# Earlier starts in a two-pass mLSTM and short-conv layer: startup DMA order, per-feature-chunk matmul waits, and staging of the next mLSTM chunk ahead of time

A Trainium2 kernel in raw Bass, reviewed for correctness before it was run.

## The reference

~~~python
import jax, jax.numpy as jnp
from jax import lax
import numpy as np
D_MODEL = 1024
BATCH = 1
SEQ = 2048
DEPTH = 1
DEC_BATCH = 8
DEC_SEQ = 4
PAST_LEN = 16384
PAGE_SIZE = 128
MIX_W = D_MODEL
MLSTM_W = MIX_W // 2
NH_M = 4
DV = MLSTM_W // NH_M
DK = DV // 2
CONV_CH = MIX_W - MLSTM_W
CONV_W = 3
D_FF = ((8 * D_MODEL + 3 * 256 - 1) // (3 * 256)) * 256
PLE_DIM = 256
CHUNK = 64
GATE_CAP = 15.0
EPS = 1e-6
PROJ_W = 2 * NH_M * DK + MLSTM_W + 2 * NH_M + MLSTM_W + 3 * CONV_CH
kernel_name = "hymba_mlstm_shortconv_decode_step"
def rmsnorm(x, g):
    xf = x.astype(jnp.float32)
    y = xf * lax.rsqrt(jnp.mean(xf * xf, axis=-1, keepdims=True) + EPS)
    return (y * g.astype(jnp.float32)).astype(x.dtype)
def mlstm_chunkwise(q, k, v, ig, lf, C0, n0, m0, chunk):
    Bn, H, S, _ = q.shape
    nc = S // chunk
    def to_chunks(a):
        a = a.reshape(a.shape[:2] + (nc, chunk) + a.shape[3:])
        return jnp.moveaxis(a, 2, 0)
    xs = tuple(to_chunks(a) for a in (q, k, v, ig, lf))
    causal = jnp.tril(jnp.ones((chunk, chunk), dtype=bool))
    def step(carry, inp):
        C, n, m = carry
        qc, kc, vc, ic, fc = inp
        b = jnp.cumsum(fc, axis=-1)
        g = b + m[..., None]
        Dm = b[..., :, None] - b[..., None, :] + ic[..., None, :]
        Dm = jnp.where(causal, Dm, -jnp.inf)
        mt = jnp.maximum(g, jnp.max(Dm, axis=-1))
        w_inter = jnp.exp(g - mt)
        s = jnp.einsum('bhtd,bhsd->bhts', qc, kc) * jnp.exp(Dm - mt[..., None])
        num = (w_inter[..., None] * jnp.einsum('bhtd,bhde->bhte', qc, C)
               + jnp.einsum('bhts,bhse->bhte', s, vc))
        den = w_inter * jnp.einsum('bhtd,bhd->bht', qc, n) + jnp.sum(s, axis=-1)
        h = num / jnp.maximum(jnp.abs(den), jnp.exp(-mt))[..., None]
        bL = b[..., -1]
        dL = bL[..., None] - b + ic
        m_new = jnp.maximum(bL + m, jnp.max(dL, axis=-1))
        a_st = jnp.exp(bL + m - m_new)
        wk = jnp.exp(dL - m_new[..., None])
        C_new = a_st[..., None, None] * C + jnp.einsum('bhs,bhsd,bhse->bhde', wk, kc, vc)
        n_new = a_st[..., None] * n + jnp.einsum('bhs,bhsd->bhd', wk, kc)
        return (C_new, n_new, m_new), h
    carry0 = (C0.astype(jnp.float32), n0.astype(jnp.float32), m0.astype(jnp.float32))
    (C, n, m), hs = lax.scan(step, carry0, xs)
    h = jnp.moveaxis(hs, 0, 2).reshape(Bn, H, S, v.shape[-1])
    return h, C, n, m
def hybrid_layer(x, pe, C0, n0, m0, conv0, chunk, g_mix, w_in, b_ig, b_fg, g_mh, conv_w, w_out,
                 g_ffn, w_gate, w_up, w_down, w_ple, g_ple, w_pg):
    Bn, S, _ = x.shape
    a = rmsnorm(x, g_mix)
    u = a @ w_in
    sizes = [NH_M * DK, NH_M * DK, MLSTM_W, NH_M, NH_M, MLSTM_W, CONV_CH, CONV_CH, CONV_CH]
    idx = [int(c) for c in np.cumsum(sizes)[:-1]]
    q, k, v, ig, fg, og, bg, cg, hc = jnp.split(u, idx, axis=-1)
    def heads(t, d):
        return t.reshape(Bn, S, NH_M, d).transpose(0, 2, 1, 3).astype(jnp.float32)
    qh = heads(q, DK) * (DK ** -0.5)
    kh = heads(k, DK)
    vh = heads(v, DV)
    igh = (GATE_CAP * jnp.tanh((ig + b_ig).astype(jnp.float32) / GATE_CAP)).transpose(0, 2, 1)
    lfh = jax.nn.log_sigmoid((fg + b_fg).astype(jnp.float32)).transpose(0, 2, 1)
    h, C, n, m = mlstm_chunkwise(qh, kh, vh, igh, lfh, C0, n0, m0, chunk)
    h = h.transpose(0, 2, 1, 3)
    h = h * lax.rsqrt(jnp.mean(h * h, axis=-1, keepdims=True) + EPS)
    h = h.reshape(Bn, S, MLSTM_W) * g_mh.astype(jnp.float32)
    h_m = (jax.nn.sigmoid(og.astype(jnp.float32)) * h).astype(x.dtype)
    z = cg * hc
    zp = jnp.concatenate([conv0.astype(z.dtype), z], axis=1)
    yconv = conv_w[0] * zp[:, 0:S]
    for j in range(1, CONV_W):
        yconv = yconv + conv_w[j] * zp[:, j:j + S]
    y_c = (bg * yconv).astype(x.dtype)
    new_conv = zp[:, S:]
    x = x + jnp.concatenate([h_m, y_c], axis=-1) @ w_out
    f = rmsnorm(x, g_ffn)
    x = x + (jax.nn.silu(f @ w_gate) * (f @ w_up)) @ w_down
    e = rmsnorm(pe @ w_ple, g_ple)
    x = x + jax.nn.sigmoid(x @ w_pg) * e
    return x, C, n, m, new_conv
def setup_inputs(seed: int = 0) -> dict:
    key = jax.random.key(seed)
    ks = jax.random.split(key, 24)
    nrm = jax.random.normal
    f32 = jnp.float32
    d = {}
    d["x_prompt"] = nrm(ks[0], (BATCH, SEQ, D_MODEL), f32)
    d["x_sample"] = nrm(ks[1], (DEC_BATCH, DEC_SEQ, D_MODEL), f32)
    d["p_prompt"] = nrm(ks[2], (DEPTH, BATCH, SEQ, PLE_DIM), f32)
    d["p_sample"] = nrm(ks[3], (DEPTH, DEC_BATCH, DEC_SEQ, PLE_DIM), f32)
    d["state_C"] = 0.5 * nrm(ks[4], (DEPTH, DEC_BATCH, NH_M, DK, DV), f32)
    d["state_n"] = 0.5 * nrm(ks[5], (DEPTH, DEC_BATCH, NH_M, DK), f32)
    d["state_m"] = 1.0 + 0.5 * nrm(ks[6], (DEPTH, DEC_BATCH, NH_M), f32)
    d["state_conv"] = nrm(ks[7], (DEPTH, DEC_BATCH, CONV_W - 1, CONV_CH), f32)
    d["g_mix"] = 1.0 + 0.02 * nrm(ks[8], (DEPTH, D_MODEL), f32)
    d["w_in"] = nrm(ks[9], (DEPTH, D_MODEL, PROJ_W), f32) * D_MODEL ** -0.5
    d["b_ig"] = 0.1 * nrm(ks[10], (DEPTH, NH_M), f32)
    d["b_fg"] = 3.0 + 0.1 * nrm(ks[11], (DEPTH, NH_M), f32)
    d["g_mh"] = 1.0 + 0.02 * nrm(ks[12], (DEPTH, MLSTM_W), f32)
    d["conv_w"] = nrm(ks[13], (DEPTH, CONV_W, CONV_CH), f32) * CONV_W ** -0.5
    d["w_out"] = nrm(ks[14], (DEPTH, MIX_W, D_MODEL), f32) * MIX_W ** -0.5
    d["g_ffn"] = 1.0 + 0.02 * nrm(ks[15], (DEPTH, D_MODEL), f32)
    d["w_gate"] = nrm(ks[16], (DEPTH, D_MODEL, D_FF), f32) * D_MODEL ** -0.5
    d["w_up"] = nrm(ks[17], (DEPTH, D_MODEL, D_FF), f32) * D_MODEL ** -0.5
    d["w_down"] = nrm(ks[18], (DEPTH, D_FF, D_MODEL), f32) * D_FF ** -0.5
    d["w_ple"] = nrm(ks[19], (DEPTH, PLE_DIM, D_MODEL), f32) * PLE_DIM ** -0.5
    d["g_ple"] = 1.0 + 0.02 * nrm(ks[20], (DEPTH, D_MODEL), f32)
    d["w_pg"] = nrm(ks[21], (DEPTH, D_MODEL, D_MODEL), f32) * D_MODEL ** -0.5
    d["g_final"] = 1.0 + 0.02 * nrm(ks[22], (D_MODEL,), f32)
    return d
def reference(x_prompt, x_sample, p_prompt, p_sample, state_C, state_n, state_m, state_conv,
              g_mix, w_in, b_ig, b_fg, g_mh, conv_w, w_out, g_ffn, w_gate, w_up, w_down,
              w_ple, g_ple, w_pg, g_final):
    xp, xs = x_prompt, x_sample
    Bp = xp.shape[0]
    Sp = xp.shape[1]
    chunk_p = min(CHUNK, Sp)
    chunk_s = xs.shape[1]
    Cp_l, np_l, mp_l, cvp_l = [], [], [], []
    Cs_l, ns_l, ms_l, cvs_l = [], [], [], []
    for i in range(DEPTH):
        w = (g_mix[i], w_in[i], b_ig[i], b_fg[i], g_mh[i], conv_w[i], w_out[i], g_ffn[i],
             w_gate[i], w_up[i], w_down[i], w_ple[i], g_ple[i], w_pg[i])
        C0 = jnp.zeros((Bp, NH_M, DK, DV), jnp.float32)
        n0 = jnp.zeros((Bp, NH_M, DK), jnp.float32)
        m0 = jnp.zeros((Bp, NH_M), jnp.float32)
        cv0 = jnp.zeros((Bp, CONV_W - 1, CONV_CH), xp.dtype)
        xp, Cp, n_p, mp, cvp = hybrid_layer(xp, p_prompt[i], C0, n0, m0, cv0, chunk_p, *w)
        xs, Cs, n_s, ms, cvs = hybrid_layer(xs, p_sample[i], state_C[i], state_n[i], state_m[i],
                                            state_conv[i], chunk_s, *w)
        Cp_l.append(Cp); np_l.append(n_p); mp_l.append(mp); cvp_l.append(cvp)
        Cs_l.append(Cs); ns_l.append(n_s); ms_l.append(ms); cvs_l.append(cvs)
    y_prompt = rmsnorm(xp, g_final)
    y_sample = rmsnorm(xs, g_final)
    C_prompt = jnp.stack(Cp_l); n_prompt = jnp.stack(np_l); m_prompt = jnp.stack(mp_l); conv_prompt = jnp.stack(cvp_l)
    C_sample = jnp.stack(Cs_l); n_sample = jnp.stack(ns_l); m_sample = jnp.stack(ms_l); conv_sample = jnp.stack(cvs_l)
    return (y_prompt, y_sample, C_prompt, n_prompt, m_prompt, conv_prompt, C_sample, n_sample, m_sample, conv_sample)
_drawn_inputs = setup_inputs
def setup_inputs(seed=0):
    import zlib
    import numpy as np
    out = dict(_drawn_inputs(seed))
    spreads = {}
    factors = {'g_mh': 8.0, 'g_ffn': 5.001, 'g_ple': 7.965, 'g_final': 2.823}
    for name, (base, spread) in spreads.items():
        noise = np.random.default_rng([zlib.crc32(name.encode()), seed]).standard_normal(out[name].shape)
        drawn = base * np.exp(spread * noise) if base else spread * noise
        out[name] = __import__('jax').numpy.asarray(drawn.astype(out[name].dtype))
    for name, factor in factors.items():
        out[name] = (out[name] * factor).astype(out[name].dtype)
    return out
~~~

## The kernel before

This version passed the check below.

Parts that the change does not touch are left out, as marked.

~~~python
from contextlib import ExitStack
import concourse.bass as bass
from concourse import mybir
ALU = mybir.AluOpType
ACT = mybir.ActivationFunctionType
F32 = mybir.dt.float32
F32R = mybir.dt.float32r
BF16 = mybir.dt.bfloat16
ds = bass.ds
P = 128
D = 1024
KC = D // P
NH, DK, DV = 4, 64, 128
PAIRS = NH // 2
DFF = 2816
FF = DFF // P
PLE = 256
GATE_CAP = 15.0
EPS = 1e-6
NB_S, NT_S = 8, 4
TS = NB_S * NT_S
TP = 1024
TM = TP + TS
NCH = TP // P
QSCALE = DK ** -0.5
NEG = -1e30
GROUP = 4
SLAB = 1024
SLABS = 8 + 1 + 16 + 8 + 2 + (5 * 12 + 6) + 8
COL_G, COL_O = 2 * NH * DK + NH * DV, 2 * NH * DK + NH * DV + 2 * NH
COL_B = COL_O + NH * DV
COL_C = COL_B + 512
COL_H = COL_C + 512
N_CONSTS = 2 + 5 + 3 + 1 + 8
# ... lines 35 to 44 left out
class Banks:
    def __init__(self):
        self.n = [0] * 8
    def take(self, b):
        self.n[b] += 1
        return self.n[b]
    def skip(self, uses, times=1):
        for b, m in uses.items():
            self.n[b] += m * times
class Fills:
    def __init__(self, banks, i, uses):
        self.base, self.i, self.uses, self.k = list(banks.n), i, uses, {b: 0 for b in uses}
    def take(self, b):
        self.k[b] += 1
        return self.base[b] + self.k[b] + self.i * self.uses[b]
class Chain:
    def __init__(self, eng, sem):
        self.eng, self.sem, self.n, self.i, self.per, self.start = eng, sem, 0, 0, 0, 0
    def loop(self, i, per):
        self.i, self.per, self.start = i, per, self.n
    def done(self, times):
        assert self.n - self.start == self.per, (self.n - self.start, self.per)
        self.n, self.i, self.per = self.start + self.per * times, 0, 0
# ... lines 68 to 71 left out
def build(nc, x_prompt, x_sample, p_prompt, p_sample, state_C, state_n, state_m, state_conv, g_mix, w_in,
# ... lines 73 to 76 left out
    spilled_x = nc.dram_tensor("spilled_x", (P, KC, TM), F32, kind="Internal").ap()
    SLOT = TM * 4
# ... lines 79 to 81 left out
    X = at("X", [P, KC, TM], F32, origin)
    AH = at("AH", [P, KC, TM], F32R, origin + 8 * SLOT)
    AL = at("AL", [P, KC, TM], F32R, origin + 16 * SLOT)
    U = at("U", [P, KC, TM], F32, origin + 24 * SLOT)
# ... lines 86 to 149 left out
    V = keep("V", [P, NH, DV + 1])
# ... lines 151 to 163 left out
    with ExitStack() as ctx:
        bank = [ctx.enter_context(nc.psum_tensor(f"bank{b}", [P, 512], F32)) for b in range(8)]
        def sem(name):
            return ctx.enter_context(nc.semaphore(name))
# ... lines 168 to 180 left out
        S = [{n: sem(f"{n}_{q}") for n in names} for q in range(2)]
# ... lines 182 to 198 left out
        CHUNK_USES = {2: 1, 3: 1, 4: 2, 5: 1, 6: 1, 7: 2}
# ... lines 200 to 204 left out
        N_SMALL = 4 + 4 + 8 + 2 * PAIRS
        def small_outputs(sp):
            def out(dst, src):
                sp.dma_start(dst, src).then_inc(small_out, 16)
            out(C_prompt[0, 0].rearrange("(j hh) d e -> (hh d) j e", hh=2), state[:, :, 0:DV])
            out(n_prompt[0, 0].rearrange("(j hh) d -> (hh d) j", hh=2), state[:, :, DV])
            out(m_prompt[0, 0].rearrange("(h a) -> h a", a=1), carry[:, :])
            out(m_sample[0].rearrange("b h -> h b"), m_out[:, :])
            for c in range(4):
                out(conv_prompt[0, 0, :, c * P:(c + 1) * P].rearrange("w p -> p w"), hist[:, c, :])
                for w in range(2):
                    out(conv_sample[0, :, w, c * P:(c + 1) * P].rearrange("b p -> p b"), convs[:, c, :, w])
            for j in range(PAIRS):
                out(C_sample[0, :, 2 * j:2 * j + 2].rearrange("b hh d e -> (hh d) b e"), Cs[:, j, :, 0:DV])
                out(n_sample[0, :, 2 * j:2 * j + 2].rearrange("b hh d -> (hh d) b"), Cs[:, j, :, DV])
        @block.sync
        def _(sp):
            banks = Banks()
            sp.dma_start(bias8[0:NH, :], b_ig.rearrange("a h -> h a")).then_inc(consts_in, 16)
            sp.dma_start(bias8[NH:2 * NH, :], b_fg.rearrange("a h -> h a")).then_inc(consts_in, 16)
            for t, g in ((gmix, g_mix[0]), (gffn, g_ffn[0]), (gple, g_ple[0]), (gfin, g_final), (gmh, g_mh[0])):
                sp.dma_start(t[:, :], g.rearrange("(c p) -> p c", p=P)).then_inc(consts_in, 16)
            for w in range(3):
                sp.dma_start(cw[:, w, :], conv_w[0, w].rearrange("(c p) -> p c", p=P)).then_inc(consts_in, 16)
            sp.dma_start(ms0[:, :], state_m[0].rearrange("b h -> h b")).then_inc(consts_in, 16)
            for c in range(4):
                for w in range(2):
                    sp.dma_start(convs[:, c, :, w], state_conv[0, :, w, c * P:(c + 1) * P].rearrange("b p -> p b"))\
                        .then_inc(consts_in, 16)
            def slab(s, p, src):
                sp.wait_ge(hi_done, s + 1)
                sp.wait_ge(lo_done, s + 1)
                sp.dma_start(wraw[p][:, :].rearrange("p (k n) -> p k n", k=src.shape[1]), src).then_inc(landed[p], 16)
            def first_slabs(q):
                for s in (q.slab0, q.slab0 + 1):
                    c0 = (s - q.slab0) * P
                    slab(s, s % 2, w_in_v[:, :, c0:c0 + P])
            first_slabs(supers[0])
            for q in supers:
                v, s0 = S[q.n], q.slab0
                par = s0 % 2
                if q.n:
                    sp.wait_ge(S[0]["y_out0"], 16 * NCH // 2)
                    sp.wait_ge(S[0]["y_out1"], 16 * NCH // 2)
                tile0 = banks.n[3]
                for p in range(2):
                    sp.dma_start(xin[p][:, :], x_prompt[0, q.n * TP + p * P:q.n * TP + (p + 1) * P, :])\
                        .then_inc(v[f"x_landed{p}"], 16)
                with sp.Fori(1, NCH // 2) as i:
                    for p in range(2):
                        sp.wait_ge(full[3], tile0 + 2 * i + p - 1)
                        sp.dma_start(xin[p][:, :], x_prompt[0, ds(i * 2 * P + (q.n * TP + p * P), P), :])\
                            .then_inc(v[f"x_landed{p}"], 16)
                if q.sample:
                    sp.wait_ge(full[3], tile0 + NCH - 1)
                    sp.dma_start(xin[0][0:TS, :], x_sample.rearrange("b s d -> (b s) d")).then_inc(v["x_landed0"], 16)
                banks.skip({2: 1, 3: 1}, q.tiles)
                was_read(sp, banks, 2, 3)
                sp.dma_start(spilled_x[:, :, 0:q.T], X[:, :, 0:q.T]).then_inc(v["x_spilled"], 16)
                banks.skip({6: q.nb})
                with sp.Fori(1, 4) as i:
                    for p in range(2):
                        slab(s0 + p + 2 * i, (par + p) % 2, w_in_v[:, :, ds(i * 2 * P + p * P, P)])
# ... lines 268 to 340 left out
                for t in range(q.tiles):
                    sp.wait_ge(free[2], banks.take(2) + 1)
                    sp.wait_ge(free[3], banks.take(3) + 1)
                    if t < NCH:
                        dst, n = y_prompt[0, q.n * TP + t * P:q.n * TP + (t + 1) * P, :], P
                    else:
                        dst, n = y_sample.rearrange("b s d -> (b s) d"), TS
                    sp.dma_start(dst, yst[t % 2][0:n, :]).then_inc(v[f"y_out{t % 2}"], 16)
            sp.wait_ge(S[1]["y_out0"], 16 * (NCH // 2 + 1))
            sp.wait_ge(S[1]["y_out1"], 16 * NCH // 2)
        @block.tensor
        def _(pe):
            banks = Banks()
            pe.sem_inc(slab_begun, 1)
            pe.wait_ge(consts_made, 1)
            def product(q, no, bk, p, kc, n, b, src=(AH, AL), begins=False):
                b0, bl = q.blocks[b]
                pe.wait_ge(free[bk], no)
                hi = whi[p][:, :].rearrange("p (k n) -> p k n", k=kc)
                lo = wlo[p][:, :].rearrange("p (k n) -> p k n", k=kc)
                o, cols_ = bank[bk][:, 0:bl], slice(n * P, (n + 1) * P)
                for k in range(kc):
                    mh, ml = src[0][:, k, b0:b0 + bl], src[1][:, k, b0:b0 + bl]
                    first = nc.tensor.matmul(o, hi[:, k, cols_], mh, start=k == 0, stop=False)
                    if begins and k == 0:
                        first.then_inc(slab_begun, 1)
                    nc.tensor.matmul(o, hi[:, k, cols_], ml, start=False, stop=False)
                    last = nc.tensor.matmul(o, lo[:, k, cols_], mh, start=False, stop=k == kc - 1)
                last.then_inc(full[bk], 1)
            def slab_ready(s):
                pe.wait_ge(lo_done, s + 3)
            def sum_over_features(q, bk=6):
                for b0, bl in q.blocks:
                    pe.wait_ge(free[bk], banks.take(bk))
                    nc.tensor.matmul(bank[bk][:, 0:bl], ones[:, 0:1].to_broadcast([P, P]), ss[:, b0:b0 + bl],
                                     start=True, stop=True).then_inc(full[bk], 1)
            def chunk_scores(v, n0, c, n=P):
                f = ChunkFills(n0, c)
# ... lines 379 to 394 left out
                last.then_inc(full[4], 1)
                pe.wait_ge(free[7], f.values)
                for h in range(NH):
                    last = nc.tensor.transpose(bank[7][0:n, h * P:(h + 1) * P], vst[:, h, 0:n], ident[:, :])
                last.then_inc(full[7], 1)
            def chunk_outputs(v, n0, c):
                f = ChunkFills(n0, c)
                pe.wait_ge(free[3], f.score + 1)
                pe.wait_ge(free[7], f.values + 1)
                pe.wait_ge(free[6], f.state)
                for bk, no, hs in ((4, f.out01, (0, 1)), (5, f.out23, (2, 3))):
                    pe.wait_ge(free[bk], no)
                    for h in hs:
                        o = bank[bk][:, (h % 2) * (DV + 1):(h % 2 + 1) * (DV + 1)]
# ... lines 409 to 419 left out
                pe.wait_ge(free[5], f.out23 + 1)
                pe.wait_ge(free[7], f.h_t)
                for h in range(NH):
                    last = nc.tensor.transpose(bank[7][:, h * n:(h + 1) * n], hn[0:n, h, :], ident[0:n, 0:n])
                last.then_inc(full[7], 1)
            def linear(q, s, uses, ready):
                with pe.Fori(0, 4) as i:
                    f = Fills(banks, i, uses)
                    k = 0
                    for p in range(2):
                        slab_ready(s + p + 2 * i)
                        for b in range(q.nb):
                            if p == 0:
                                ready(b)
                            product(q, f.take(k % 2), k % 2, (s + p) % 2, KC, 0, b, begins=b == 0)
                            k += 1
                banks.skip(uses, 4)
            for q in supers:
                v, s0, nb = S[q.n], q.slab0, q.nb
                par = s0 % 2
                uses = {0: nb, 1: nb}
                def x_tile(f, p, n, landed_value):
                    pe.wait_ge(v[f"x_landed{p}"], landed_value)
                    for bk in (2, 3):
                        pe.wait_ge(free[bk], f.take(bk))
                        for c in range(4):
                            cc = (bk - 2) * 4 + c
                            last = nc.tensor.transpose(bank[bk][:, c * n:(c + 1) * n], xin[p][0:n, cc * P:(cc + 1) * P],
                                                       ident[0:n, 0:n])
                        last.then_inc(full[bk], 1)
                with pe.Fori(0, NCH // 2) as i:
                    f = Fills(banks, i, {2: 2, 3: 2})
                    for p in range(2):
                        x_tile(f, p, P, 16 * i + 16)
                banks.skip({2: 2, 3: 2}, NCH // 2)
                if q.sample:
                    x_tile(banks, 0, TS, 16 * (NCH // 2 + 1))
                pe.wait_ge(v["x_sum"], KC - 1)
                sum_over_features(q)
                linear(q, s0, uses, lambda b: pe.wait_ge(v["low"], KC * (b + 1)))
                slab_ready(s0 + 8)
                for b in range(nb):
                    product(q, banks.take(b % 2), b % 2, par, KC, 0, b, begins=b == 0)
                was_read(pe, banks, 0, 1)
                lf, columns, pairs, over_chunk = prep_fills(banks, q)
                for b, (b0, bl) in enumerate(q.blocks):
                    pe.wait_ge(free[2 + b], lf[b])
                    nc.tensor.matmul(bank[2 + b][0:NH, 0:bl], ident[0:2 * NH, NH:2 * NH], G[0:2 * NH, b0:b0 + bl],
                                     start=True, stop=True).then_inc(full[2 + b], 1)
                pe.wait_ge(v["rows_exp"], 3)
                pe.wait_ge(free[5], columns)
                for r, row in enumerate((CS, LF, EM)):
# ... lines 472 to 477 left out
                for j in range(PAIRS):
                    for b0, bl in q.blocks:
                        bk, no = pairs[k]
                        pe.wait_ge(free[bk], no)
                        nc.tensor.matmul(bank[bk][:, 0:bl], pair_rows[:, j, :], W[0:NH, b0:b0 + bl], start=True, stop=True)\
                            .then_inc(full[bk], 1)
# ... lines 484 to 512 left out
                if q.sample:
                    f = ChunkFills(n0, NCH)
                    chunk_scores(v, n0, NCH, TS)
                    pe.wait_ge(free[3], f.score + 1)
                    pe.wait_ge(free[7], f.values + 1)
                    pe.wait_ge(batch_queries, NH)
                    pe.wait_ge(states_in, 16 * 2 * PAIRS)
                    for bk, no, hs in ((4, f.out01, (0, 1)), (5, f.out23, (2, 3))):
                        pe.wait_ge(free[bk], no)
                        for h in hs:
                            o = bank[bk][0:TS, (h % 2) * (DV + 1):(h % 2 + 1) * (DV + 1)]
# ... lines 524 to 546 left out
                    for t in range(2):
                        for c in range(2):
                            o = bank[bk][:, (2 * t + c) * P:(2 * t + c + 1) * P]
                            last = nc.tensor.transpose(o, pst[:, 2 * g + t, c * P:(c + 1) * P], ident[:, :])
                    last.then_inc(full[bk], 1)
                if q.sample:
                    pe.wait_ge(free[6], banks.take(6))
                    for c in range(2):
                        last = nc.tensor.transpose(bank[6][:, c * TS:(c + 1) * TS], pst_s[0:TS, c * P:(c + 1) * P],
                                                   ident[0:TS, 0:TS])
                    last.then_inc(full[6], 1)
                s = s0 + 25
                linear(q, s, uses, lambda b: pe.wait_ge(v["mix_lo"], KC))
                s += 8
                pe.wait_ge(v["res_sum"], KC * nb + 2)
                sum_over_features(q)
                was_read(pe, banks, 2, 3, 4, 5)
                k = 0
                for p in range(2):
                    slab_ready(s)
                    for n in range(4):
                        for b in range(nb):
                            product(q, banks.take(k % 2), k % 2, s % 2, 2, n, b, (hid[:, 0], hid[:, 1]),
                                    begins=n == 0 and b == 0)
                            k += 1
                    s += 1
                def up_chunk(f, s, p, first):
                    for w in range(2):
                        slab_ready(s + w)
                        for b in range(nb):
                            if first and w == 0:
                                pe.wait_ge(v["low2"], KC * (b + 1))
                            product(q, f.take(3 * w + b), 3 * w + b, (p + w) % 2, KC, 0, b, begins=b == 0)
                def down(f, s, p, size, h_count):
                    nw = SLAB // size // P
                    k = 0
                    for m in range(KC // nw):
                        slab_ready(s + m)
                        for n in range(nw):
                            for b in range(nb):
                                if m == 0 and n == 0:
                                    pe.wait_ge(v["h_lo"], h_count + nb)
                                product(q, f.take(6 + k % 2), 6 + k % 2, (p + m) % 2, size, n, b, (hid[:, 0], hid[:, 1]),
                                        begins=n == 0 and b == 0)
                                k += 1
                ffn_uses = {b: 4 for b in range(nb)}
                ffn_uses.update({3 + b: 4 for b in range(nb)})
                ffn_uses.update({6: 4 * nb, 7: 4 * nb})
                with pe.Fori(0, 4) as g:
                    f = Fills(banks, g, ffn_uses)
                    for c in range(GROUP):
                        up_chunk(f, s + 2 * c + 12 * g, s % 2, c == 0)
                    down(f, s + 8 + 12 * g, s % 2, GROUP, GROUP * nb * (g + 1))
                banks.skip(ffn_uses, 4)
                s += 48
                for size, chunks in ((4, 20), (2, 22)):
                    if size == 2:
                        pe.wait_ge(v["e_sum"], KC * nb + 2)
                        sum_over_features(q)
                    for c in range(size):
                        up_chunk(banks, s, s % 2, False)
                        s += 2
                    down(banks, s, s % 2, size, nb * chunks)
                    s += size
                linear(q, s, uses, lambda b: pe.wait_ge(v["x3_lo"], (KC - 1) * nb + b + 1))
                s += 8
                assert s == s0 + SLABS
                pe.wait_ge(v["x4_sum"], KC * nb + 2)
                sum_over_features(q)
                for t in range(q.tiles):
                    n = P if t < NCH else TS
                    last_block = (t * P + n - 1) // q.blocks[0][1]
                    pe.wait_ge(v["y_t"], KC * (last_block + 1))
                    for bk in (2, 3):
                        pe.wait_ge(free[bk], banks.take(bk))
                        for c in range(4):
                            last = nc.tensor.transpose(bank[bk][0:n, c * P:(c + 1) * P],
# ... lines 624 to 626 left out
        def _(act):
            banks = Banks()
            act.sem_inc(hi_done, 2)
            act.wait_ge(consts_made, 1)
            act.wait_ge(consts_in, 16 * N_CONSTS)
            def next_high(s, i=0, step=0):
                p = s % 2
# ... lines 634 to 641 left out
            def high_of_normed(v, q, m, normed, high):
                c, (b0, bl) = m % KC, q.blocks[m // KC]
                act.wait_ge(v[normed], m + 1)
                nc.scalar.activation(AH[:, c, b0:b0 + bl], tmp[m % 3][:, 0:bl], ACT.Copy).then_inc(v[high], 1)
            def chunk_exps(v, n0, c, p, n=P):
                f = ChunkFills(n0, c)
# ... lines 648 to 653 left out
                last.then_inc(free[2], 1)
                act.wait_ge(full[7], f.values)
                nc.scalar.activation(V[0:n, :, 0:DV], bank[7][0:n, :].rearrange("p (h e) -> p h e", h=NH), ACT.Copy)\
                    .then_inc(free[7], 1)
            def chunk_squares(v, n0, c, n=P):
                f = ChunkFills(n0, c)
                act.wait_ge(free[3], f.score + 1)
                for bk, no, hs in ((4, f.out01, (0, 1)), (5, f.out23, (2, 3))):
                    act.wait_ge(full[bk], no)
                    for h in hs:
                        o = (h % 2) * (DV + 1)
                        last = nc.scalar.activation(expE[0:n, h, :], bank[bk][0:n, o:o + DV], ACT.Square,
                                                    scale=DV ** -0.5, accum_out=ss4[0:n, h:h + 1])
                last.then_inc(v["sq_done"], 1)
            def chunk_out(n0, c, tok, n=P):
                act.wait_ge(full[7], ChunkFills(n0, c).h_t)
                nc.scalar.activation(X[:, 4:8, tok], bank[7][:, 0:NH * n].rearrange("p (h t) -> p h t", h=NH), ACT.Copy)\
                    .then_inc(free[7], 1)
            next_high(0)
            for q in supers:
# ... lines 674 to 721 left out
                for row, src, scale in ((EM, M, -1.0), (W, W, 1.0), (LF, LF, 1.0)):
                    nc.scalar.activation(row[0:NH, 0:q.T], src[0:NH, 0:q.T], ACT.Exp, scale=scale).then_inc(v["rows_exp"], 1)
                n0 = list(banks.n)
                loop_uses = {0: 2 * nb, 1: 2 * nb}
                with act.Fori(0, 4) as i:
                    f = Fills(banks, i, loop_uses)
                    k = nb % 2
                    for n in range(4):
# ... lines 730 to 735 left out
                        for b0, bl in q.blocks:
                            no = f.take(k % 2)
                            if n < 2:
                                act.wait_ge(full[k % 2], no)
                                if n == 1:
                                    act.wait_ge(v["conv_done"], i + 1)
# ... lines 742 to 756 left out
                for m in (4, 5, 6, 7):
                    nc.scalar.activation(AH[:, m, 0:q.T], U[:, m, 0:q.T], ACT.Copy).then_inc(v["mix_hi"], 1)
                for m in range(4):
                    nc.scalar.activation(U[:, m, 0:q.T], U[:, m, 0:q.T], ACT.Sigmoid).then_inc(v["sig_o"], 1)
                for m in range(4):
                    act.wait_ge(v["merged"], m + 1)
                    nc.scalar.activation(AH[:, m, 0:q.T], U[:, m, 0:q.T], ACT.Copy).then_inc(v["mix_hi"], 1)
                for g in range(NCH // 2):
                    act.wait_ge(full[2 + g], banks.take(2 + g))
                    src = bank[2 + g][:, :].rearrange("p (t c n) -> p c t n", t=2, c=2)
                    dst = hid[:, 0, 0:2, 2 * g * P:(2 * g + 2) * P].rearrange("p c (t n) -> p c t n", t=2)
                    nc.scalar.activation(dst, src, ACT.Copy).then_inc(v["p_hi"], 1)
                if q.sample:
                    act.wait_ge(full[6], banks.take(6))
# ... lines 771 to 795 left out
                def up_chunk(f, s, i, hc, count):
                    next_high(s + 1, i, 12)
                    for b, (b0, bl) in enumerate(q.blocks):
                        act.wait_ge(full[b], f.take(b))
                        act.wait_ge(v["h_lo"], count + b + 1)
                        nc.scalar.activation(sl[:, b0:b0 + bl], bank[b][:, 0:bl], ACT.Silu).then_inc(free[b], 1)
                    next_high(s + 2, i, 12)
# ... lines 803 to 824 left out
                for size in (4, 2):
# ... lines 826 to 832 left out
                    for m in range(size):
                        next_high(s + 1)
                        for n in range(KC // size * nb):
                            no = banks.take(6 + k % 2)
                            if size == 2:
                                c, (b0, bl) = k // nb, q.blocks[k % nb]
                                act.wait_ge(free[6 + k % 2], no + 1)
                                nc.scalar.activation(AH[:, c, b0:b0 + bl], X[:, c, b0:b0 + bl], ACT.Copy).then_inc(v["x3_hi"], 1)
                            k += 1
                        s += 1
# ... lines 843 to 887 left out
        def _(dve):
# ... lines 889 to 895 left out
            dve.wait_ge(consts_made, 1)
            dve.wait_ge(consts_in, 16 * N_CONSTS)
            own = Chain(dve, dve_own)
            def copy_at(out, in_):
                return nc.vector.tensor_scalar(out, in_, 1.0, None, ALU.mult)
            def normalise(v, q, g, normed, high, low):
                total = KC * q.nb
                def low_part(m):
                    c, (b0, bl) = m % KC, q.blocks[m // KC]
                    dve.wait_ge(v[high], m + 1)
                    nc.vector.tensor_tensor(AL[:, c, b0:b0 + bl], tmp[m % 3][:, 0:bl], AH[:, c, b0:b0 + bl],
                                            ALU.subtract).then_inc(v[low], 1)
                for m in range(total):
                    c, b, (b0, bl) = m % KC, m // KC, q.blocks[m // KC]
# ... lines 910 to 912 left out
                    if m >= 3:
                        dve.wait_ge(v[low], m - 2)
                    nc.vector.scalar_tensor_tensor(tmp[m % 3][:, 0:bl], X[:, c, b0:b0 + bl], g[:, c:c + 1],
                                                   ss[:, b0:b0 + bl], ALU.mult, ALU.mult).then_inc(v[normed], 1)
# ... lines 917 to 930 left out
            def chunk_heads(v, n0, c, p, n=P):
                f = ChunkFills(n0, c)
                dve.wait_ge(v["sq_done"], c + 1)
                for bk, no, h in ((4, f.out01, 0), (5, f.out23, 2)):
                    dve.wait_ge(full[bk], no)
                    den = bank[bk][0:n, 0:2 * (DV + 1)].rearrange("p (h e) -> p h e", h=2)[:, :, DV]
                    own.link(nc.vector.scalar_tensor_tensor(dm[0:n, h:h + 2], den, -1.0, colst[p][0:n, 8 + h:10 + h],
# ... lines 938 to 946 left out
            for q in supers:
                v, s0, nb = S[q.n], q.slab0, q.nb
                T = q.T
# ... lines 950 to 1024 left out
                for j in range(PAIRS):
                    for b0, bl in q.blocks:
                        bk, no = pairs[k]
                        dve.wait_ge(full[bk], no)
                        nc.vector.scalar_tensor_tensor(qw[:, j, b0:b0 + bl], X[:, j, b0:b0 + bl], QSCALE,
                                                       bank[bk][:, 0:bl], ALU.mult, ALU.mult).then_inc(free[bk], 1)
# ... lines 1031 to 1038 left out
                def state_update(c, p):
                    dve.wait_ge(full[6], ChunkFills(n0, c).state)
                    for j in range(PAIRS):
                        last = nc.vector.scalar_tensor_tensor(state[:, j, :], state[:, j, :], colst[p][:, 12 + j:13 + j],
                                                              bank[6][:, j * (DV + 1):(j + 1) * (DV + 1)], ALU.mult, ALU.add)
                    last.then_inc(free[6], 1)
                with dve.Fori(0, 4) as i:
# ... lines 1046 to 1056 left out
                    for b, (b0, bl) in enumerate(q.blocks):
                        dve.wait_ge(free[turns[nb + b][0]], turns[nb + b][1] + 1)
                        bk, no = turns[2 * nb + b]
                        dve.wait_ge(full[bk], no)
                        z = zbuf[:, 2 + b0:2 + b0 + bl]
                        nc.vector.tensor_tensor(z, z, bank[bk][:, 0:bl], ALU.mult).then_inc(free[bk], 1)
                    for b in range(2):
                        bk, no = turns[2 * nb + nb - 1 - b]
                        dve.wait_ge(free[bk], no + 1)
                    own.link(copy_at(zbuf[:, 0:2], hist[:, i, :]))
                    own.link(copy_at(hist[:, i, :], zbuf[:, TP:TP + 2]))
# ... lines 1068 to 1086 left out
                    for b, (b0, bl) in enumerate(q.blocks):
                        bk, no = turns[3 * nb + b]
                        dve.wait_ge(full[bk], no)
                        nc.vector.tensor_tensor(U[:, i + 4, b0:b0 + bl], cv[:, b0:b0 + bl], bank[bk][:, 0:bl], ALU.mult)\
                            .then_inc(free[bk], 1)
# ... lines 1092 to 1118 left out
                def mix_low(m, hi_count):
                    dve.wait_ge(v["mix_hi"], hi_count)
                    nc.vector.tensor_tensor(AL[:, m, 0:T], U[:, m, 0:T], AH[:, m, 0:T], ALU.subtract).then_inc(v["mix_lo"], 1)
                was_read(dve, banks, 7)
                for m in range(4):
# ... lines 1124 to 1158 left out
                def up_chunk(f, hc, count):
# ... lines 1160 to 1164 left out
                    for b, (b0, bl) in enumerate(q.blocks):
                        dve.wait_ge(v["h_hi"], count + b + 1)
                        nc.vector.tensor_tensor(hid[:, 1, hc, b0:b0 + bl], sl[:, b0:b0 + bl], hid[:, 0, hc, b0:b0 + bl],
                                                ALU.subtract).then_inc(v["h_lo"], 1)
                def down(f, low_too):
                    for k in range(KC * nb):
                        c, (b0, bl) = k // nb, q.blocks[k % nb]
                        no = f.take(6 + k % 2)
                        dve.wait_ge(full[6 + k % 2], no)
                        x = X[:, c, b0:b0 + bl]
                        nc.vector.tensor_tensor(x, x, bank[6 + k % 2][:, 0:bl], ALU.add).then_inc(free[6 + k % 2], 1)
# ... lines 1176 to 1179 left out
                def final_low(k):
                    c, (b0, bl) = k // nb, q.blocks[k % nb]
                    dve.wait_ge(v["x3_hi"], k + 1)
                    nc.vector.tensor_tensor(AL[:, c, b0:b0 + bl], X[:, c, b0:b0 + bl], AH[:, c, b0:b0 + bl],
                                            ALU.subtract).then_inc(v["x3_lo"], 1)
                ffn_uses = {b: 4 for b in range(nb)}
                ffn_uses.update({3 + b: 4 for b in range(nb)})
# ... lines 1187 to 1237 left out
        def _(pool):
# ... lines 1239 to 1258 left out
            pool.sem_inc(consts_made, 1)
            def next_low(s, i=0, step=0):
                p = s % 2
                pool.wait_ge(hi_done, s + 3 + step * i)
                nc.gpsimd.tensor_tensor(wlo[p][:, :], wraw[p][:, :], whi[p][:, :], ALU.subtract).then_inc(lo_done, 1)
            def clear_sums(v, q, name):
                nc.gpsimd.memset(ss[:, 0:q.T], 0.0).then_inc(v[name], 1)
            def add_square(v, q, name, squares, k, b, turn=0):
                b0, bl = q.blocks[b]
                pool.wait_ge(v[squares], k + 1 + turn)
                pool.wait_ge(v[name], k + 2 + turn)
                nc.gpsimd.tensor_tensor(ss[:, b0:b0 + bl], ss[:, b0:b0 + bl], tmp[k % 2][:, 0:bl], ALU.add)\
                    .then_inc(v[name], 1)
            next_low(0)
            for q in supers:
# ... lines 1274 to 1280 left out
                next_low(s0 + 9)
                banks.skip(uses, 4)
                for b in range(nb):
                    banks.take(b % 2)
                lf, columns, pairs, over_chunk = prep_fills(banks, q)
                n0 = list(banks.n)
                pool.wait_ge(full[4], over_chunk)
                for t in (qz[:, :, :], qwz[:, :, :], rz[:, :]):
                    nc.gpsimd.memset(t, 0.0).then_inc(v["stage_clear"], 1)
                nc.gpsimd.memset(V[:, :, DV:], 1.0).then_inc(v["stage_clear"], 1)
                pool.wait_ge(v["stage_clear"], 4)
                was_read(pool, banks, 4, 5, 6, 7)
                def stage(c, p, tok, n=P):
                    pool.wait_ge(full[6], ChunkFills(n0, c).state - 1)
                    made.link(nc.gpsimd.tensor_copy(kst[:, :, 0:n], X[:, 2:4, tok]))
                    for half in range(2):
                        r = slice(half * DK, (half + 1) * DK)
                        made.link(nc.gpsimd.tensor_copy(qz[r, half:NH:2, 0:n], X[r, 0:2, tok]))
                        made.link(nc.gpsimd.tensor_copy(qwz[r, half:NH:2, 0:n], qw[r, :, tok]))
                    made.link(nc.gpsimd.tensor_copy(vst[:, :, 0:n], X[:, 4:8, tok]))
                    made.link(nc.gpsimd.tensor_copy(rz[0:NH, 0:n], R1[0:NH, tok]))
                    made.link(nc.gpsimd.tensor_copy(colst[p][0:n, 0:12].rearrange("p (r h) -> p r h", r=3), cols[0:n, :, c, :]))
                    nc.gpsimd.tensor_copy(colst[p][:, 12:14], decay[:, :, c if n == P else 0]).then_inc(v["staged"], 1)
                def root(c, n=P):
                    pool.wait_ge(v["root_in"], c + 1)
                    nc.gpsimd.tensor_tensor(rr[0:n, :], tt[0:n, :], neg_half[0:n, :], ALU.pow).then_inc(v["root_done"], 1)
                with pool.Fori(0, 4) as i:
                    made.loop(i, 2 * 8)
                    for m in range(2):
                        c = 2 * i + m
                        stage(c, m, ds(c * P, P))
                        next_low(s0 + 10 + 2 * m, i, 4)
                        next_low(s0 + 11 + 2 * m, i, 4)
                        root(c)
                made.done(4)
                banks.skip({0: 2 * nb, 1: 2 * nb}, 4)
                banks.skip(CHUNK_USES, NCH)
                if q.sample:
                    stage(NCH, 0, slice(TP, TM), TS)
                    made.link(nc.gpsimd.memset(batch_t[:, :, :], 1.0))
                    select(batch_t[:, :, :], [[-NT_S, NB_S], [1, TS]], 0, 0, ALU.is_ge, 0.0)
                    select(batch_t[:, :, :], [[NT_S, NB_S], [-1, TS]], NT_S - 1, 0, ALU.is_ge, 0.0)
                    was_read(pool, banks, 0, 1)
                    pool.wait_ge(v["staged"], NCH + 1)
                    for h in range(NH):
                        nc.gpsimd.tensor_tensor(qb[:, h, :, :], qwz[:, h, 0:TS].unsqueeze(1).to_broadcast([P, NB_S, TS]),
                                                batch_t[:, :, :], ALU.mult).then_inc(batch_queries, 1)
                    root(NCH, TS)
                    banks.skip(CHUNK_USES)
                    banks.skip({2: 2, 3: 2, 6: 1})
                was_filled(pool, banks, 2, 3, 4, 5, 6, 7)
# ... lines 1332 to 1340 left out
                for p in range(2):
                    next_low(s + 1)
                    s += 1
                pool.wait_ge(v["low2"], KC * nb)
                clear_sums(v, q, "e_sum")
                with pool.Fori(0, 4) as g:
# ... lines 1347 to 1352 left out
                for n in range(18):
                    next_low(s + 1)
                    s += 1
                pool.wait_ge(v["e_done"], KC)
                clear_sums(v, q, "x4_sum")
                turns = 4 - q.sample
# ... lines 1359 to 1378 left out
INS = ["x_prompt", "x_sample", "p_prompt", "p_sample", "state_C", "state_n", "state_m", "state_conv", "g_mix", "w_in",
       "b_ig", "b_fg", "g_mh", "conv_w", "w_out", "g_ffn", "w_gate", "w_up", "w_down", "w_ple", "g_ple", "w_pg", "g_final"]
OUTS = [("y_prompt", (1, 2 * TP, D)), ("y_sample", (NB_S, NT_S, D)), ("C_prompt", (1, 1, NH, DK, DV)),
# ... lines 1382 to 1384 left out
def kernel(**inputs):
# ... lines 1386 to 1390 left out
    for name in INS:
        a = np.ascontiguousarray(inputs[name])
        arrays[name] = a
        args.append(nc.dram_tensor(name, a.shape, F32, kind="ExternalInput").ap())
    for name, shape in OUTS:
        args.append(nc.dram_tensor(name, shape, F32, kind="ExternalOutput").ap())
# ... lines 1397 to 1400 left out
~~~

## The change

The change removes idle time at three places. The sync queue sends the first two x tiles before the constants and the first weight slabs, so the transposes can begin sooner. The tensor engine waits for its split operands one feature chunk at a time inside `product`, instead of waiting for a whole block or group before the first matmul. The pool engine stages chunk c+1 while chunk c is still in flight: `stage_scores` refills the buffers of the score phase once that phase has ended, and `stage_outputs` refills `qwz` and `colst` once the state matmul has ended.

~~~diff
--- before.py
+++ after.py
@@ -219,28 +219,28 @@
                 out(n_sample[0, :, 2 * j:2 * j + 2].rearrange("b hh d -> (hh d) b"), Cs[:, j, :, DV])
         @block.sync
         def _(sp):
             banks = Banks()
-            sp.dma_start(bias8[0:NH, :], b_ig.rearrange("a h -> h a")).then_inc(consts_in, 16)
-            sp.dma_start(bias8[NH:2 * NH, :], b_fg.rearrange("a h -> h a")).then_inc(consts_in, 16)
-            for t, g in ((gmix, g_mix[0]), (gffn, g_ffn[0]), (gple, g_ple[0]), (gfin, g_final), (gmh, g_mh[0])):
-                sp.dma_start(t[:, :], g.rearrange("(c p) -> p c", p=P)).then_inc(consts_in, 16)
-            for w in range(3):
-                sp.dma_start(cw[:, w, :], conv_w[0, w].rearrange("(c p) -> p c", p=P)).then_inc(consts_in, 16)
-            sp.dma_start(ms0[:, :], state_m[0].rearrange("b h -> h b")).then_inc(consts_in, 16)
-            for c in range(4):
-                for w in range(2):
-                    sp.dma_start(convs[:, c, :, w], state_conv[0, :, w, c * P:(c + 1) * P].rearrange("b p -> p b"))\
-                        .then_inc(consts_in, 16)
+            def constants():
+                sp.dma_start(bias8[0:NH, :], b_ig.rearrange("a h -> h a")).then_inc(consts_in, 16)
+                sp.dma_start(bias8[NH:2 * NH, :], b_fg.rearrange("a h -> h a")).then_inc(consts_in, 16)
+                for t, g in ((gmix, g_mix[0]), (gffn, g_ffn[0]), (gple, g_ple[0]), (gfin, g_final), (gmh, g_mh[0])):
+                    sp.dma_start(t[:, :], g.rearrange("(c p) -> p c", p=P)).then_inc(consts_in, 16)
+                for w in range(3):
+                    sp.dma_start(cw[:, w, :], conv_w[0, w].rearrange("(c p) -> p c", p=P)).then_inc(consts_in, 16)
+                sp.dma_start(ms0[:, :], state_m[0].rearrange("b h -> h b")).then_inc(consts_in, 16)
+                for c in range(4):
+                    for w in range(2):
+                        sp.dma_start(convs[:, c, :, w], state_conv[0, :, w, c * P:(c + 1) * P].rearrange("b p -> p b"))\
+                            .then_inc(consts_in, 16)
             def slab(s, p, src):
                 sp.wait_ge(hi_done, s + 1)
                 sp.wait_ge(lo_done, s + 1)
                 sp.dma_start(wraw[p][:, :].rearrange("p (k n) -> p k n", k=src.shape[1]), src).then_inc(landed[p], 16)
             def first_slabs(q):
                 for s in (q.slab0, q.slab0 + 1):
                     c0 = (s - q.slab0) * P
                     slab(s, s % 2, w_in_v[:, :, c0:c0 + P])
-            first_slabs(supers[0])
             for q in supers:
                 v, s0 = S[q.n], q.slab0
                 par = s0 % 2
                 if q.n:
@@ -249,8 +249,11 @@
                 tile0 = banks.n[3]
                 for p in range(2):
                     sp.dma_start(xin[p][:, :], x_prompt[0, q.n * TP + p * P:q.n * TP + (p + 1) * P, :])\
                         .then_inc(v[f"x_landed{p}"], 16)
+                if q.n == 0:
+                    constants()
+                    first_slabs(q)
                 with sp.Fori(1, NCH // 2) as i:
                     for p in range(2):
                         sp.wait_ge(full[3], tile0 + 2 * i + p - 1)
                         sp.dma_start(xin[p][:, :], x_prompt[0, ds(i * 2 * P + (q.n * TP + p * P), P), :])\
@@ -352,16 +355,18 @@
         def _(pe):
             banks = Banks()
             pe.sem_inc(slab_begun, 1)
             pe.wait_ge(consts_made, 1)
-            def product(q, no, bk, p, kc, n, b, src=(AH, AL), begins=False):
+            def product(q, no, bk, p, kc, n, b, src=(AH, AL), begins=False, ready=None):
                 b0, bl = q.blocks[b]
                 pe.wait_ge(free[bk], no)
                 hi = whi[p][:, :].rearrange("p (k n) -> p k n", k=kc)
                 lo = wlo[p][:, :].rearrange("p (k n) -> p k n", k=kc)
                 o, cols_ = bank[bk][:, 0:bl], slice(n * P, (n + 1) * P)
                 for k in range(kc):
                     mh, ml = src[0][:, k, b0:b0 + bl], src[1][:, k, b0:b0 + bl]
+                    if ready:
+                        ready(b, k)
                     first = nc.tensor.matmul(o, hi[:, k, cols_], mh, start=k == 0, stop=False)
                     if begins and k == 0:
                         first.then_inc(slab_begun, 1)
                     nc.tensor.matmul(o, hi[:, k, cols_], ml, start=False, stop=False)
@@ -428,11 +433,10 @@
                     k = 0
                     for p in range(2):
                         slab_ready(s + p + 2 * i)
                         for b in range(q.nb):
-                            if p == 0:
-                                ready(b)
-                            product(q, f.take(k % 2), k % 2, (s + p) % 2, KC, 0, b, begins=b == 0)
+                            product(q, f.take(k % 2), k % 2, (s + p) % 2, KC, 0, b, begins=b == 0,
+                                    ready=ready if p == 0 else None)
                             k += 1
                 banks.skip(uses, 4)
             for q in supers:
                 v, s0, nb = S[q.n], q.slab0, q.nb
@@ -455,9 +459,9 @@
                 if q.sample:
                     x_tile(banks, 0, TS, 16 * (NCH // 2 + 1))
                 pe.wait_ge(v["x_sum"], KC - 1)
                 sum_over_features(q)
-                linear(q, s0, uses, lambda b: pe.wait_ge(v["low"], KC * (b + 1)))
+                linear(q, s0, uses, lambda b, k: pe.wait_ge(v["low"], KC * b + k + 1))
                 slab_ready(s0 + 8)
                 for b in range(nb):
                     product(q, banks.take(b % 2), b % 2, par, KC, 0, b, begins=b == 0)
                 was_read(pe, banks, 0, 1)
@@ -555,9 +559,9 @@
                         last = nc.tensor.transpose(bank[6][:, c * TS:(c + 1) * TS], pst_s[0:TS, c * P:(c + 1) * P],
                                                    ident[0:TS, 0:TS])
                     last.then_inc(full[6], 1)
                 s = s0 + 25
-                linear(q, s, uses, lambda b: pe.wait_ge(v["mix_lo"], KC))
+                linear(q, s, uses, lambda b, k: pe.wait_ge(v["mix_lo"], KC))
                 s += 8
                 pe.wait_ge(v["res_sum"], KC * nb + 2)
                 sum_over_features(q)
                 was_read(pe, banks, 2, 3, 4, 5)
@@ -569,47 +573,48 @@
                             product(q, banks.take(k % 2), k % 2, s % 2, 2, n, b, (hid[:, 0], hid[:, 1]),
                                     begins=n == 0 and b == 0)
                             k += 1
                     s += 1
+                def normed_ready(b, k):
+                    pe.wait_ge(v["low2"], KC * b + k + 1)
                 def up_chunk(f, s, p, first):
                     for w in range(2):
                         slab_ready(s + w)
                         for b in range(nb):
-                            if first and w == 0:
-                                pe.wait_ge(v["low2"], KC * (b + 1))
-                            product(q, f.take(3 * w + b), 3 * w + b, (p + w) % 2, KC, 0, b, begins=b == 0)
-                def down(f, s, p, size, h_count):
+                            product(q, f.take(3 * w + b), 3 * w + b, (p + w) % 2, KC, 0, b, begins=b == 0,
+                                    ready=normed_ready if first and w == 0 else None)
+                def down(f, s, p, size, before):
+                    def hidden_ready(b, k):
+                        pe.wait_ge(v["h_lo"], nb * (before + 1) + nb * k + b + 1)
                     nw = SLAB // size // P
                     k = 0
                     for m in range(KC // nw):
                         slab_ready(s + m)
                         for n in range(nw):
                             for b in range(nb):
-                                if m == 0 and n == 0:
-                                    pe.wait_ge(v["h_lo"], h_count + nb)
                                 product(q, f.take(6 + k % 2), 6 + k % 2, (p + m) % 2, size, n, b, (hid[:, 0], hid[:, 1]),
-                                        begins=n == 0 and b == 0)
+                                        begins=n == 0 and b == 0, ready=hidden_ready if m == 0 and n == 0 else None)
                                 k += 1
                 ffn_uses = {b: 4 for b in range(nb)}
                 ffn_uses.update({3 + b: 4 for b in range(nb)})
                 ffn_uses.update({6: 4 * nb, 7: 4 * nb})
                 with pe.Fori(0, 4) as g:
                     f = Fills(banks, g, ffn_uses)
                     for c in range(GROUP):
                         up_chunk(f, s + 2 * c + 12 * g, s % 2, c == 0)
-                    down(f, s + 8 + 12 * g, s % 2, GROUP, GROUP * nb * (g + 1))
+                    down(f, s + 8 + 12 * g, s % 2, GROUP, GROUP * g)
                 banks.skip(ffn_uses, 4)
                 s += 48
-                for size, chunks in ((4, 20), (2, 22)):
+                for size, before in ((4, 16), (2, 20)):
                     if size == 2:
                         pe.wait_ge(v["e_sum"], KC * nb + 2)
                         sum_over_features(q)
                     for c in range(size):
                         up_chunk(banks, s, s % 2, False)
                         s += 2
-                    down(banks, s, s % 2, size, nb * chunks)
+                    down(banks, s, s % 2, size, before)
                     s += size
-                linear(q, s, uses, lambda b: pe.wait_ge(v["x3_lo"], (KC - 1) * nb + b + 1))
+                linear(q, s, uses, lambda b, k: pe.wait_ge(v["x3_lo"], k * nb + b + 1))
                 s += 8
                 assert s == s0 + SLABS
                 pe.wait_ge(v["x4_sum"], KC * nb + 2)
                 sum_over_features(q)
@@ -1289,35 +1294,48 @@
                     nc.gpsimd.memset(t, 0.0).then_inc(v["stage_clear"], 1)
                 nc.gpsimd.memset(V[:, :, DV:], 1.0).then_inc(v["stage_clear"], 1)
                 pool.wait_ge(v["stage_clear"], 4)
                 was_read(pool, banks, 4, 5, 6, 7)
-                def stage(c, p, tok, n=P):
-                    pool.wait_ge(full[6], ChunkFills(n0, c).state - 1)
+                def stage_scores(c, tok, n=P):
+                    pool.wait_ge(full[7], ChunkFills(n0, c).values - 2)
                     made.link(nc.gpsimd.tensor_copy(kst[:, :, 0:n], X[:, 2:4, tok]))
                     for half in range(2):
                         r = slice(half * DK, (half + 1) * DK)
                         made.link(nc.gpsimd.tensor_copy(qz[r, half:NH:2, 0:n], X[r, 0:2, tok]))
-                        made.link(nc.gpsimd.tensor_copy(qwz[r, half:NH:2, 0:n], qw[r, :, tok]))
                     made.link(nc.gpsimd.tensor_copy(vst[:, :, 0:n], X[:, 4:8, tok]))
                     made.link(nc.gpsimd.tensor_copy(rz[0:NH, 0:n], R1[0:NH, tok]))
+                def stage_outputs(c, p, tok, n=P):
+                    pool.wait_ge(full[6], ChunkFills(n0, c).state - 1)
+                    for half in range(2):
+                        r = slice(half * DK, (half + 1) * DK)
+                        made.link(nc.gpsimd.tensor_copy(qwz[r, half:NH:2, 0:n], qw[r, :, tok]))
                     made.link(nc.gpsimd.tensor_copy(colst[p][0:n, 0:12].rearrange("p (r h) -> p r h", r=3), cols[0:n, :, c, :]))
                     nc.gpsimd.tensor_copy(colst[p][:, 12:14], decay[:, :, c if n == P else 0]).then_inc(v["staged"], 1)
                 def root(c, n=P):
                     pool.wait_ge(v["root_in"], c + 1)
                     nc.gpsimd.tensor_tensor(rr[0:n, :], tt[0:n, :], neg_half[0:n, :], ALU.pow).then_inc(v["root_done"], 1)
-                with pool.Fori(0, 4) as i:
+                def chunk(i, m, stage_next=True):
+                    c = 2 * i + m
+                    next_low(s0 + 10 + 2 * m, i, 4)
+                    if stage_next:
+                        stage_scores(c + 1, ds((c + 1) * P, P))
+                        stage_outputs(c + 1, 1 - m, ds((c + 1) * P, P))
+                    next_low(s0 + 11 + 2 * m, i, 4)
+                    root(c)
+                stage_scores(0, slice(0, P))
+                stage_outputs(0, 0, slice(0, P))
+                with pool.Fori(0, 3) as i:
                     made.loop(i, 2 * 8)
-                    for m in range(2):
-                        c = 2 * i + m
-                        stage(c, m, ds(c * P, P))
-                        next_low(s0 + 10 + 2 * m, i, 4)
-                        next_low(s0 + 11 + 2 * m, i, 4)
-                        root(c)
-                made.done(4)
+                    chunk(i, 0)
+                    chunk(i, 1)
+                made.done(3)
+                chunk(3, 0)
+                chunk(3, 1, stage_next=False)
                 banks.skip({0: 2 * nb, 1: 2 * nb}, 4)
                 banks.skip(CHUNK_USES, NCH)
                 if q.sample:
-                    stage(NCH, 0, slice(TP, TM), TS)
+                    stage_scores(NCH, slice(TP, TM), TS)
+                    stage_outputs(NCH, 0, slice(TP, TM), TS)
                     made.link(nc.gpsimd.memset(batch_t[:, :, :], 1.0))
                     select(batch_t[:, :, :], [[-NT_S, NB_S], [1, TS]], 0, 0, ALU.is_ge, 0.0)
                     select(batch_t[:, :, :], [[NT_S, NB_S], [-1, TS]], NT_S - 1, 0, ALU.is_ge, 0.0)
                     was_read(pool, banks, 0, 1)
~~~

## The check

The check is the build for the chip, then a run in the instruction-level simulator with its race detector on. The run must end, and the outputs must be finite and agree with the reference within bounds. The ways it can end:

A. it passes
B. a data race: two accesses to the same memory (SBUF, PSUM or DRAM) that nothing orders, a PSUM bank conflict among them
C. a semaphore race: a wait that different increments can meet, or an increment or clear that is not ordered with a wait and can change what the wait sees
D. deadlock or hang: instructions wait on each other for ever, whether the build finds the cycle, the simulator stops, or the run times out
E. NaN or inf turns up in an output or on the way
F. wrong values: finite, but they differ from the reference by more than the check allows
G. a read of memory that was never written or still holds another tile's data, or an access out of bounds
H. the build refuses the kernel: no space, an operand or instruction that the hardware rules do not allow, or a check of the builder such as low-precision accumulation
I. the chip stops the program with an error

## The review, before the run

**Pool staging: score buffers.** `kst`, `qz`, `vst` and `rz` are single-buffered. `stage_scores(c+1)` waits for `full[7] >= values(c+1) - 2`. Bank 7 is filled twice per chunk (`CHUNK_USES` has `7: 2`), so that value is `values(c)`. The `vst` transposes carrying it end `chunk_scores`, after the hidden score, row and key matmuls. Matmuls complete in program order (Trainium skill, "TensorE: Matmul & The Clock Gate"), so all score reads are over. The visible part of `chunk_outputs` reads none of the four. For c=0 the wait is `n0[7] - 1`, which `was_read(pool, banks, 4, 5, 6, 7)` already covers.

**Pool staging: output buffers.** `stage_outputs(c+1)` waits for `state(c)`. The state matmul follows both output groups in `chunk_outputs`, so `qwz` is free. `colst[1-m]` was last used by chunk c-1.
- `state_update(c-1)` raises `free[6]`, and `chunk_outputs(c)` waits for `free[6] >= f.state`.
- The heads of c-1 precede PE's wait for `free[5] >= out23+1` of chunk c-1.
- The exps of c-1 precede the V copy that PE waits for.

So overwriting before `root(c)` is safe. Scores of c+1 still start only after the heads of c, because PE waits for `free[5]` before transposing `hn`.

**X.** Staging c+1 reads the columns of c+1, while `chunk_out(c)` writes the columns of c. `chunk_out(c+1)` follows `staged`.

**Counts.** One stage has 8 links: 1 + 2 + 1 + 1 in scores, 2 + 1 in outputs. Two per trip match `made.loop(i, 2 * 8)`. The total is 8 + 3·16 + 8 = 64, as before. Chunks staged are 0, then 1 to 6 in the loop, then 7 in `chunk(3, 0)`. The parity `1 - m` equals (c+1) % 2. Slabs lowered run from `s0+10` to `s0+25`, as before.

**Deadlock.** The pool now waits for `state(c)` between the low parts of slabs `s0+10+2m+4i` and `s0+11+2m+4i`. PE must reach `state(c)` without the second slab. PE's loop body is hidden. The old order put `root(c)` after the low part of `s0+11+2m`. That low part needs its high part, which presumably needs `s0+10+2m` begun. So PE transposes `hn` of c only after product n=2m+1 has begun. For c=2i+1 that is n=3, the last slab of a trip; by symmetry c=2i sits at n=1. Both use slabs already lowered. The state matmul comes before the wait that depends on `root(c)`, so the pool does not wait on itself. This is the place that deserves the least trust, since it rests on hidden lines.

**Matmul waits.**
- `low` and `low2` grow block-major (`m % KC`, `m // KC`), so `KC*b + k + 1` is exact.
- `x3_lo` grows feature-major (`k // nb`, `k % nb`), so `k*nb + b + 1` is exact.
- `h_lo` carries an initial nb, as the old `h_count + nb` shows. Chunk before+k, block b ends at `nb*(before+1) + nb*k + b + 1`. For the loop's last product this is nb·(4g+5), the old value. For before=16 and before=20 it gives 21·nb and 23·nb, again the old values.
- A low part is made from its high part, so both operands are ready.
- For `low`, a finished block has met the same final count as before, so evacuation into X is no earlier relative to its reads.
- `slab_begun` still rises at a slab's first matmul, when earlier slabs are complete.

**Sync queue.** Constants still number 19 (`N_CONSTS`) and are issued before the first wait on `full[3]`, so ACT and DVE get past `consts_in`. Slabs 0 and 1 need `hi_done` and `lo_done` of at most 2, which the initial increments supply. DMA waits use full multiples of 16, as the Trainium skill's "DMA: Bandwidth & Descriptors" requires.

**Numerics, shapes and build.** Products and accumulation order are unchanged. Integer chunk indices already worked for the sample chunk. `ds` with plain integers in `chunk(3, 0)` is ordinary.

What remains is a staging buffer that shares memory with something live during a chunk, in the hidden declarations.

Chances: A 83%, B 5%, C 1%, D 6%, E 1%, F 1%, G 1%, H 2%, I 0%.

Forecast: A

## The result

The version passed the check.

## Which parts matter

Each of these was run through the same check:

- the change without its part at lines 573 to 590 (from `def up_chunk(f, s, p, first):`) of the kernel before: failed with a data race ("RaceCondition: Single-core race (core 0) / READ(hid_53) without proper synchronization with prior op WRITE(hid_53) which is Activation instruction #279, but this READ is only synchronized with Activation instructions through #278. / Prior Instruction I-8473 : ACT Activation wait:S[free3]>=R[Activation_tmp_8470] out=[dt.float32r@hid_53_set+3168:[[8448, 128], [1, 512]]] in=[dt.float32@sl_117_set:[[1056, 128], [1, 512]], 0, 1, 0] func=ActivationFunctionType.Copy  update:S[h_hi_0]++1")

## Why

**The wait on `h_lo`.** This is the only place that a run with a part left out tests. DVE raises `h_lo` once per chunk and block, chunk by chunk. The count at the FFN already stands at nb, as the old wait `h_count + nb` shows. Chunk `before + k`, block b is therefore finished at `nb * (before + 1) + nb * k + b + 1`, which is the value in `hidden_ready`. The last value needed per `down` equals the old one: nb·(4g+5) in the loop, then 21·nb and 23·nb.

The run without the part from `def up_chunk(f, s, p, first):` keeps the old `up_chunk`, whose `low2` wait asks for the whole block, and the old `down`, whose callers already pass the new argument. The old body then waits for `h_count + nb` with `h_count` equal to `GROUP * g`, a number of chunks without the factor nb and without the group being read. The failing access belongs to super 0 (`h_hi_0`), where blocks are 512 long and T is 1024, so nb = 2. The wait becomes 4g + 2 where 8g + 10 is needed.

The tool reports an unsynchronised read of `hid_53` against an ACT write at offset 3168 = 3·1056, which is the high plane of the group's fourth chunk, block 0. The message does not name the reader. The wait that the run changes for a read of `hid` is the one in the tensor engine's `down`, so no other wait on the tensor engine orders that read. The run does not show the old waits to be wrong, because the version before passed with them and their matching callers. It shows that the callers and the body must change together.

**Order of the other counts.** `low` runs block by block (`m % KC`, `m // KC`), so `KC * b + k + 1` is exact, and the review takes `low2` to run the same way. `x3_lo` runs feature by feature (`k // nb`, `k % nb`), so its wait is `k * nb + b + 1`. Using the first formula there would ask for 2 at b = 0, k = 1, when feature 1, block 0 is the third increment for nb = 2. That slip was not run.

**Pool, score buffers.** `stage_scores(c + 1)` refills `kst`, `qz`, `vst` and `rz` after `full[7]` reaches `values - 2`. Bank 7 has two fills per chunk, so this is `values(c)`, raised by the last transposes of `chunk_scores(c)`. A wait for `values - 3` would itself no longer hold the refill of `vst` back until those transposes are done (not run).

**Pool, output buffers.** `stage_outputs(c + 1)` keeps the old wait on `full[6]`, the state matmul of c, which the review takes to follow the reads of `qwz` (those lines are left out). `colst` alternates by `1 - m`. The buffer it refills served chunk c-1, whose readers precede the waits on `free[5]`, `free[6]` and `free[7]` that PE has passed by then, as the review argues.

**Order on the pool.** In code order the pool does `next_low(s0 + 10 + 2 * m, i, 4)`, stages c+1 (which waits for `state(c)`), does the next `next_low`, then `root(c)`. PE must raise `state(c)` without the second slab and without `root(c)`. Those lines are partly left out. The pass shows that no cycle arises in this run.

**Chain counts.** A stage has 8 links; 8 + 3·16 + 8 = 64, as before. The assertion in `Chain.done` checks the 16 per trip.

**Startup.** Slabs 0 and 1 ask for `hi_done` and `lo_done` of at most 2, and the constants are issued before the first wait on `full[3]`.

**Not settled.** No run leaves out the pool part, the startup part or the waits passed to `linear`, and the failing run, which also drops the new `low2` wait, says nothing about that wait. Whether each of those waits is the tightest one, and how much time is gained, is not shown.

## On a chip

Nothing shown ran on a chip, so float32r rounding there and any gain in time are open. The code orders every shared buffer that was checked by semaphores, together with the order in which an engine completes its instructions, rather than by timing. The Trainium skill's page "PSUM — Partial Sum Buffer" says that a PSUM collision on a chip raises an error instead of stalling, so the `free` and `full` waits must hold there as they did in the simulator.

## The review in hindsight

The forecast was right. The deciding step was counting `h_lo` with its initial nb and comparing the last values: "For the loop's last product this is nb·(4g+5), the old value", and 21·nb and 23·nb for the two later groups. The run with the old `down` body shows that this count carries the result, since a wait of 4g + 2 in its place is a race on `hid`.

The step that told `x3_lo` (feature-major) from `low` (block-major) closed the other likely slip.

The review put its least trust in the pool waiting for `state(c)`, and said that this rested on lines it could not see. The pass settles that there is no deadlock here. It did not say outright that the last parameter of `down` changed its meaning from an `h_lo` count to a number of chunks, though its numbers for all three calls cover it.

## What to carry to other kernels

When one coarse wait becomes a wait per piece, write down the order in which the producer counts the pieces, add whatever the semaphore already holds, and check that the last fine wait equals the old coarse one. When a helper's argument changes its unit, here from an `h_lo` count to a number of chunks, check each caller with numbers: the old body with the new argument still built and failed only as a data race.
